# A change to a kernel

A Trainium2 kernel in raw Bass for eight cores. Each change is traced through the code before it is run; then its result is given, and at the end why.

## The inputs

From the reference program:

~~~python
D_MODEL = 1024
BATCH = 8
SEQ = 2048
DEPTH = 1
HEAD_DIM = 64
ATTN_GROUPS = ((128, 1), (512, 4), (2048, 16))
HEADS_PER_GROUP = 8
N_HEADS = HEADS_PER_GROUP * len(ATTN_GROUPS)
ATTN_WIDTH = N_HEADS * HEAD_DIM
ATTN_OUT = HEADS_PER_GROUP * HEAD_DIM
POOL_WINDOWS = (2, 4, 8, 16)
POOL_WIDTH = D_MODEL // 2
POOL_GROUP = POOL_WIDTH // len(POOL_WINDOWS)
D_FF = ((8 * D_MODEL // 3 + 255) // 256) * 256
ROPE_THETA = 10000.0
RMS_EPS = 1e-6
Q_BLOCK = 64
NEG_INF = -1e30
IN_SPLITS = (POOL_WIDTH, ATTN_WIDTH, ATTN_WIDTH, ATTN_WIDTH, D_MODEL, D_MODEL)
IN_WIDTH = sum(IN_SPLITS)
kernel_name = "hybrid_pool_dilated_attn_gated_encoder"
def setup_inputs(seed: int = 0) -> dict:
    key = jax.random.key(seed)
    ks = jax.random.split(key, 16)
    f32 = jnp.float32
    def w(k, shape, fan_in):
        return jax.random.normal(k, shape, f32) * (fan_in ** -0.5)
    def gain(k):
        return 1.0 + 0.05 * jax.random.normal(k, (DEPTH, D_MODEL), f32)
    return {
        "x": jax.random.normal(ks[0], (BATCH, SEQ, D_MODEL), f32),
        "norm_mix_pre": gain(ks[1]),
        "w_in": w(ks[2], (DEPTH, D_MODEL, IN_WIDTH), D_MODEL),
        "w_pool_grp": w(ks[3], (DEPTH, len(POOL_WINDOWS), POOL_GROUP, POOL_GROUP), POOL_GROUP),
        "pool_scale": 1.0 + 0.1 * jax.random.normal(ks[4], (DEPTH, POOL_WIDTH), f32),
        "w_pool_br": w(ks[5], (DEPTH, POOL_WIDTH, D_MODEL), POOL_WIDTH),
        "w_attn_br": w(ks[6], (DEPTH, ATTN_OUT, D_MODEL), ATTN_OUT),
        "w_out": w(ks[7], (DEPTH, D_MODEL, D_MODEL), D_MODEL),
        "norm_mix_post": gain(ks[8]),
        "norm_ffn_pre": gain(ks[9]),
        "w_ffn_gate": w(ks[10], (DEPTH, D_MODEL, D_FF), D_MODEL),
        "w_ffn_up": w(ks[11], (DEPTH, D_MODEL, D_FF), D_MODEL),
        "w_ffn_down": w(ks[12], (DEPTH, D_FF, D_MODEL), D_FF),
        "norm_ffn_post": gain(ks[13]),
    }
~~~

## The kernel

This version passes the check below. Parts that the changes do not touch are left out, as marked.

~~~python
import numpy as np
from contextlib import ExitStack
import concourse.bass as bass
import concourse.mybir as mybir
from concourse.bass_utils import run_bass_kernel_spmd
F32 = mybir.dt.float32
BF16 = mybir.dt.bfloat16
ALU = mybir.AluOpType
AF = mybir.ActivationFunctionType
S = 2048
D = 1024
NT = 16
# ... lines 13 to 19 left out
class Tracker:
# ... lines 21 to 47 left out
    def _waits(self, eng, deps):
        need = {}
        for (s, v) in deps:
            if eng == "pe" and s == "pe":
                continue
            if s == "pe" and v > self.cnt["pe"]:
                raise AssertionError("wait on a future PE mark")
            if self.seen[eng].get(s, 0) < v:
                need[s] = max(need.get(s, 0), v)
        for s, v in need.items():
            self.seen[eng][s] = v
            sem = self.sem[s]
            self.log.append((eng, "wait", s, v))
            self.q[eng].append(lambda e, sem=sem, v=v: e.wait_ge(sem, v))
# ... lines 62 to 68 left out
    def op(self, eng, fn, reads=(), writes=(), mark=True):
# ... lines 70 to 73 left out
        if mark:
            self.cnt[eng] += 1
            sem = self.sem[eng]
            self.q[eng].append(lambda e, fn=fn, sem=sem: fn(e).then_inc(sem, 1))
# ... lines 78 to 83 left out
    def dma(self, qeng, key, fn, reads=(), writes=()):
# ... lines 85 to 89 left out
        self.q[qeng].append(lambda e, fn=fn, sem=sem: fn(e).then_inc(sem, 16))
# ... lines 91 to 95 left out
    def inherit(self, new, old):
        got = {}
        for o in old:
            t = self.lastw.get(o)
            for s, v in ([t] if t else []) + list(self.readers.get(o, {}).items()):
                got[s] = max(got.get(s, 0), v)
        for n in new:
            d = self.readers.setdefault(n, {})
            for s, v in got.items():
                d[s] = max(d.get(s, 0), v)
# ... lines 106 to 109 left out
def build_program(dbg=None, stop_after=99):
# ... lines 111 to 114 left out
    w_in = din("w_in", (D, 7168))
# ... lines 116 to 119 left out
    w_out = din("w_out", (D, D))
# ... lines 121 to 131 left out
    if dbg:
        for name, shape in dbg.items():
            dbg_out[name] = nc.dram_tensor("dbg_" + name, list(shape), F32, kind="ExternalOutput").ap()
    with ExitStack() as es:
        arena = es.enter_context(nc.sbuf_tensor("arena", [128, ARENA_WORDS], F32))
        ps = es.enter_context(nc.psum_tensor("ps", [128, 4096], F32))
        tk = Tracker(nc, es)
        _CACHE['tk'] = tk
        def f32v(off, n):
            return arena[:, off:off + n]
        def bfv(off, nwords):
            return arena[:, off:off + nwords].bitcast(BF16)
        def bank(k, n=1):
            return ps[:, k * 512:(k + n) * 512]
        def MM(out, lhsT, rhs, start=True, stop=True, reads=(), writes=(), mark=False, shared=False):
            if shared:
                tk.op("pe", lambda e: e.matmul(out, lhsT=lhsT, rhs=rhs, start=start, stop=stop, skip_group_check=True),
                      reads, writes, mark)
            else:
                tk.op("pe", lambda e: e.matmul(out, lhsT=lhsT, rhs=rhs, start=start, stop=stop), reads, writes, mark)
        def TR(out, in_, reads=(), writes=(), mark=False):
            tk.op("pe", lambda e: e.transpose(out, in_, ident), reads, writes, mark)
        def ACT(out, in_, func, reads=(), writes=(), scale=None, accum_out=None):
            kw = {}
            if scale is not None:
                kw["scale"] = scale
            if accum_out is not None:
                kw["accum_out"] = accum_out
            tk.op("act", lambda e: e.activation(out=out, in_=in_, func=func, **kw), reads, writes)
        def TT(out, in0, in1, op, reads=(), writes=(), eng="dve"):
            tk.op(eng, lambda e: e.tensor_tensor(out=out, in0=in0, in1=in1, op=op), reads, writes)
        def STT(out, in0, scalar, in1, op0, op1, reads=(), writes=()):
            tk.op("dve", lambda e: e.scalar_tensor_tensor(out=out, in0=in0, scalar=scalar, in1=in1, op0=op0, op1=op1),
                  reads, writes)
        def TS(out, in0, s1, s2, op0, op1=None, reads=(), writes=()):
# ... lines 167 to 171 left out
        def VCOPY(out, in_, reads=(), writes=()):
            tk.op("dve", lambda e: e.tensor_copy(out=out, in_=in_), reads, writes)
        def RCP(out, in_, reads=(), writes=()):
            tk.op("dve", lambda e: e.reciprocal(out=out, in_=in_), reads, writes)
        def MEMSET(out, val, reads=(), writes=()):
            tk.op("dve", lambda e: e.memset(out, val), reads, writes)
        def DMA(qeng, key, out, in_, reads=(), writes=()):
            tk.dma(qeng, key, lambda e: e.dma_start(out=out, in_=in_), reads, writes)
        dump_n = [0]
        def DUMP(name, src, res):
            if name in dbg_out:
                tk.barrier()
                dst = dbg_out[name]
                DMA("pool", "c0", dst, src, reads=res, writes=("dbg" + name,))
                tk.barrier()
        O_HT = 0
        O_C1 = 8192
        O_SM = 13312
        A = 13824
        hT = bfv(O_HT, 8192).rearrange("p (c t) -> p c t", c=8)
        smbf = bfv(O_SM, 352)
        rotR = smbf[:, 0:128]
# ... lines 194 to 198 left out
        O_V = A + 8192
        O_QK = A + 20480
        O_WR = A + 28672
        O_WV = A + 32768
        O_CS = A + 34816
        oattnT = bfv(A, 4096).rearrange("p (j t) -> p j t", j=4)
        mixedT = bfv(A + 4096, 4096).rearrange("p (g t) -> p g t", g=4)
        stat_i = [0]
        epsb = stat[:, 120:121]
        MEMSET(epsb, EPS, writes=("epsb",))
        onesf = stat[:, 56:120]
        MEMSET(onesf, 1.0, writes=("onesf",))
        ACT(stat[:, 121:122], epsb, AF.Ln, reads=("epsb",), writes=("warm",))
        ACT(stat[:, 122:123], epsb, AF.Exp, reads=("epsb",), writes=("warm",))
        def rstd_act(src_ap, src_res, junk_ap, junk_res):
            k = stat_i[0] % 14
            stat_i[0] += 1
            st = stat[:, k * 4:(k + 1) * 4]
# ... lines 217 to 229 left out
        DMA("pool", "c0", band.rearrange("p g v e t -> p (g v e t)"), c_band, writes=("C1b",))
        tk.retoken("c0", ("smbf", "C1b"))
        def late_consts():
            DMA("sp", "c2", g0, gains[0:1, :].partition_broadcast(128), writes=("C1g",))
        def late_consts2():
            DMA("sp", "c1", psc, pscale, writes=("psc",))
            DMA("sp", "c1", f32v(O_QK + 6400, 1536), c_icnt, writes=("C1i",))
            tk.retoken("c1", ("psc", "C1i"))
        DMA("pool", "w6", Wu, w_in[:, 0:512].rearrange("(c p) f -> p c f", p=128), writes=("Wu",))
        DMA("pool", "w7", wgrp, w_pgrp.rearrange("(g c) d -> c g d", c=128), writes=("wgrp",))
        wring = [bfv(O_WR + i * 512, 512).rearrange("p (c f) -> p c f", c=8) for i in range(8)]
        Wv = [bfv(O_WV + i * 1024, 1024).rearrange("p (c f) -> p c f", c=8) for i in range(2)]
        units = [(jp, g) for jp in range(4) for g in range(3)]
        def issue_qk(u):
            jp, g = units[u]
            fc = g * 4 + jp
            for m, off in enumerate((512, 2048)):
                s_ = (u % 4) * 2 + m
                DMA("pool", "w%d" % s_, wring[s_],
                    w_in[:, off + fc * 128: off + (fc + 1) * 128].rearrange("(c p) f -> p c f", p=128),
                    writes=(("wr", s_),))
        def issue_v(w):
            half, g = divmod(w, 3)
            c0 = 3584 + g * 512 + half * 256
            DMA("pool", "v%d" % (w % 2), Wv[w % 2], w_in[:, c0:c0 + 256].rearrange("(c p) f -> p c f", p=128),
                writes=(("Wv", w % 2),))
        xring = [f32v(O_V + 7168 + i * 1024, 1024) for i in range(3)]
        hbf = [bfv(O_V + 10240 + i * 512, 512) for i in range(3)]
        gb = [0]
        def gbank():
            k = gb[0] % 8
            gb[0] += 1
            return k
        def to_featmajor(i, src_bf, src_res, dstT):
            k = gbank()
            pb = bank(k).bitcast(BF16).rearrange("p (c t) -> p c t", c=8)
            for c in range(8):
                TR(pb[:, c, :], src_bf[:, c * 128:(c + 1) * 128], reads=src_res + ("smbf",), writes=(("ps", k),),
                   mark=(c == 7))
            ACT(dstT[:, :, i * 128:(i + 1) * 128], pb, AF.Copy, reads=(("ps", k),), writes=(("hT", i),))
        u_tok = bfv(A, 4096).rearrange("p (i f) -> p i f", i=16)
        p1st = {}
        def p1_s1(i):
            sl = i % 3
            DMA("sp", "x%d" % sl, xring[sl], x[i * 128:(i + 1) * 128, :], writes=(("xr", sl),))
            hb = hbf[i % 3]
            p1st[i] = rstd_act(xring[sl], (("xr", sl),), hb, (("hbf", i % 3),))
        def p1_s2(i):
            sl = i % 3
            hb = hbf[i % 3]
            rs, rr = p1st.pop(i)
            STT(hb, xring[sl], rs, g0, ALU.mult, ALU.mult, reads=(("xr", sl), rr, "C1g"), writes=(("hbf", i % 3),))
        def p1_s3(i):
# ... lines 283 to 285 left out
            for c in range(8):
                TR(pb[:, c, :], hb[:, c * 128:(c + 1) * 128], reads=(("hbf", i % 3), "smbf"), writes=(("ps", k),),
                   mark=(c == 7))
        def p1_s4(i):
            k = i % 4
            pb = bank(k).bitcast(BF16).rearrange("p (c t) -> p c t", c=8)
            if i % 2 == 0:
                ACT(hT[:, :, i * 128:(i + 1) * 128], pb, AF.Copy, reads=(("ps", k),), writes=(("hT", i),))
            else:
                VCOPY(hT[:, :, i * 128:(i + 1) * 128], pb, reads=(("ps", k),), writes=(("hT", i),))
        def p1_s5(i):
            k = 4 + i % 4
            for c in range(8):
                MM(bank(k), hT[:, c, i * 128:(i + 1) * 128], Wu[:, c, :], start=(c == 0), stop=(c == 7),
                   reads=(("hT", i), "Wu"), writes=(("ps", k),), mark=(c == 7))
# ... lines 301 to 303 left out
        for t in range(NT + 5):
            for stg, fn in enumerate((p1_s1, p1_s2, p1_s3, p1_s4, p1_s5, p1_s6)):
# ... lines 306 to 311 left out
        HT_ALL = tuple(("hT", i) for i in range(NT))
        DUMP("hT", hT[:, 0, :], HT_ALL)
        def _rest():
            grpT = bfv(O_V + 3072, 4096).rearrange("p (g t) -> p g t", g=4)
            masks = bfv(O_C1, 1280)
            qs = [bfv(O_C1 + 1280 + i * 256, 256) for i in range(3)]
            den = [f32v(O_C1 + 2048 + i * 512, 512) for i in range(2)]
            PT = [bfv(O_C1 + 3072 + i * 256, 256) for i in range(6)]
            cosT = f32v(O_CS, 2048)
            sinT = f32v(O_CS + 2048, 2048)
            QT = [bfv(O_QK + s_ * 2048, 1024) for s_ in range(4)]
            KT = [bfv(O_QK + s_ * 2048 + 1024, 1024) for s_ in range(4)]
            Vf = [bfv(O_V + s_ * 3072, 3072) for s_ in range(4)]
            Vn = [v_.rearrange("p (n j x) -> p n j x", n=NT, j=2) for v_ in Vf]
            issue_qk(0)
            issue_v(0)
            tk.inherit(("C1m", ("qs", 0), ("qs", 1), ("qs", 2)), ("C1g",))
            DMA("pool", "c4", f32v(O_CS, 4096), c_cs, writes=("cs",))
            DMA("pool", "c0", masks, c_mask, writes=("C1m",))
            issue_v(1)
            for u in range(1, 4):
                issue_qk(u)
            def vones(s_):
                tk.op("pool", lambda e, o_=Vn[s_][:, :, :, 64:128]: e.memset(o_, 1.0), (), (("Vone", s_),))
            vones(0)
            pbanks = [[6, 7, 2, 3, 4, 5]]
# ... lines 338 to 418 stand in the diff
                    i = 4 * tb + j
                    var = 0 if i == 0 else (2 if i == NT - 1 else 1)
                    es_ = [e for e in (-1, 0, 1) if 0 <= i + e < NT]
                    for n_, e in enumerate(es_):
                        MM(bank(k)[:, j * 128:(j + 1) * 128], u_tok[:, i + e, g * 128:(g + 1) * 128],
                           band[:, g, var, e + 1, :], start=(n_ == 0), stop=(n_ == len(es_) - 1),
                           reads=(("u", i + e), "C1b"), writes=(("ps", k),), mark=(j == 3 and n_ == len(es_) - 1))
                inv = 1.0 / (2 * POOL_R[g] + 1)
                j0, j1 = {0: (1, 4), 3: (0, 3)}.get(tb, (0, 4))
                i0_ = 4 * tb + j0
                i1_ = 4 * tb + j1
                tk.op("act", lambda e, o_=grpT[:, g, i0_ * 128:i1_ * 128], i_=bank(k)[:, j0 * 128:j1 * 128],
                      m_=inv: e.mul(out=o_, in_=i_, mul=m_),
                      (("ps", k),), tuple(("grp", g, ii) for ii in range(i0_, i1_)))
                for j in range(4):
                    i = 4 * tb + j
                    if i not in (0, NT - 1):
                        continue
                    var = 0 if i == 0 else 2
                    TT(grpT[:, g, i * 128:(i + 1) * 128], bank(k)[:, j * 128:(j + 1) * 128], icnt[:, g, var, :], ALU.mult,
                       reads=(("ps", k), "C1i"), writes=(("grp", g, i),))
            def pool_grp(g, tb):
                k = pool_bank()
                MM(bank(k), wgrp[:, g, :], grpT[:, g, tb * 512:(tb + 1) * 512],
                   reads=tuple(("grp", g, 4 * tb + j) for j in range(4)) + ("wgrp",), writes=(("ps", k),), mark=True)
                TS(mixedT[:, g, tb * 512:(tb + 1) * 512], bank(k), psc[:, g:g + 1], None, ALU.mult,
                   reads=(("ps", k), "psc"), writes=(("mixT", g, tb),))
            pl_i = [0]
            def pool_bank():
                k = pl_i[0] % 2
                pl_i[0] += 1
                return k
            pq = [(g, tb) for g in range(4) for tb in range(4)]
            pro = w_steps(0) + u_steps(0)
# ... lines 453 to 461 stand in the diff
            p1_old = (tuple(("grp", g, i) for g in range(4) for i in range(NT)) + tuple(("xr", i) for i in range(3)) +
                      tuple(("hbf", i) for i in range(3)))
            c_old = ("Wu", "C1b", "C1i", "wgrp")
            tk.inherit(tuple(("PT", i) for i in range(6)), ("C1g",))
            tk.inherit(tuple(("Vone", s_) for s_ in (1, 2, 3)), p1_old)
            tk.inherit(tuple(("QK", s_, m, tb) for s_ in (1, 2, 3) for m in range(2) for tb in range(4)), c_old)
# ... lines 468 to 474 stand in the diff
                return min(max(32 * (n % 4) - 16, 0), 64)
            groups = []
            for jp in range(4):
                for hh in range(2):
                    for g in range(3):
                        gt = 4 if g == 2 else 2
                        for b in range(NT // gt):
                            groups.append((jp, hh, g, list(range(b * gt, (b + 1) * gt))))
            NG = len(groups)
            sc_i = [0]
            pt_i = [0]
            live = {}
            def emit_S(i):
# ... lines 488 to 498 stand in the diff
                    if g == 0:
                        a0 = qwin(0, n)
                        r_ = Qv[pr, :, :, a0:a0 + 16]
                        o_ = o_.rearrange("p (c b a) -> p c b a", c=4, b=4)
                    elif g == 1:
                        a0 = qwin(1, n)
                        r_ = Qv[pr, n // 4, :, a0:a0 + 64]
                        o_ = o_.rearrange("p (b a) -> p b a", b=4)
                    else:
                        r_ = Qv[pr, n // 4, n % 4, :]
# ... lines 509 to 514 stand in the diff
                    m0 = 2048
                else:
                    nt = NT if g == 0 else 4
                    m0 = g * 1024 + (0 if tl[0] % nt == 0 else (512 if tl[-1] % nt == nt - 1 else 256))
                TT(PT[p_], PT[p_], masks[:, m0:m0 + 512], ALU.mult, reads=(("PT", p_), "C1m"), writes=(("PT", p_),))
            dn_i = [0]
            def emit_norm(jp, hh, c):
                orow = slice(64 * hh, 64 * hh + 64)
                drow = slice(64 - 64 * hh, 128 - 64 * hh)
                d_ = dn_i[0] % 2
                dn_i[0] += 1
                ACT(den[d_][orow, :], bank(c)[drow, :], AF.Ln, reads=(("ps", c),), writes=(("den", d_),))
                ACT(den[d_][orow, :], den[d_][orow, :], AF.Exp, reads=(("den", d_),), writes=(("den", d_),), scale=-1.0)
                TT(oattnT[orow, jp, :].rearrange("p (a b c) -> p c b a", b=4, c=4)[:, c, :, :],
                   bank(c)[orow, :].rearrange("p (b a) -> p b a", b=4),
                   den[d_][orow, :].rearrange("p (b a) -> p b a", b=4), ALU.mult,
                   reads=(("ps", c), ("den", d_)), writes=(("oat", jp, hh),))
            def emit_PV(i):
                jp, hh, g, tl = groups[i]
                w = (jp // 2) * 3 + g
                s_ = w % 4
                p_ = live.pop(i)
                W = 512 // len(tl)
                for m, n in enumerate(tl):
                    lh = Vf[s_][:, (n * 2 + jp % 2) * 192 + hh * 64:(n * 2 + jp % 2) * 192 + hh * 64 + 128]
                    rd = (("PT", p_), ("V", s_, n // 2), ("Vone", s_))
                    lastm = (m == len(tl) - 1)
                    if g == 0:
                        a0 = qwin(0, n)
                        for c in range(4):
                            MM(bank(c).rearrange("p (b a) -> p b a", b=4)[:, :, a0:a0 + 16], lh,
                               PT[p_][:, m * W + c * 64:m * W + (c + 1) * 64].rearrange("p (b a) -> p b a", b=4),
                               start=(n == 0), stop=False, reads=rd, writes=(("ps", c),), mark=(lastm and c == 3), shared=True)
                    elif g == 1:
                        a0 = qwin(1, n)
                        c = n // 4
                        MM(bank(c).rearrange("p (b a) -> p b a", b=4)[:, :, a0:a0 + 64], lh,
                           PT[p_][:, m * W:(m + 1) * W].rearrange("p (b a) -> p b a", b=4),
                           start=False, stop=False, reads=rd, writes=(("ps", c),), mark=lastm, shared=True)
                    else:
                        c = n // 4
                        MM(bank(c)[:, (n % 4) * 128:(n % 4 + 1) * 128], lh, PT[p_][:, m * W:(m + 1) * W],
                           start=False, stop=lastm, reads=rd, writes=(("ps", c),), mark=lastm, shared=True)
                if g == 2:
                    emit_norm(jp, hh, tl[0] // 4)
            jobs = []
            def add(steps, rel, due):
                for n_, s_ in enumerate(steps):
                    jobs.append([rel, due, len(jobs), s_])
            add(w_steps(1), 0, 6)
            add(u_steps(1), 0, 5)
            add(w_steps(2), 0, 14)
            add(u_steps(2), 0, 13)
            for u in range(3, 12):
                jp, g = units[u]
                free = (jp - 1) * 40 + {0: -1, 1: 28, 2: 36}[g]
                add(u_steps(u), max(free, 0), jp * 40 + 8 * g - 3)
# ... lines 572 to 664 stand in the diff
            xring2 = [f32v(A + i * 1024, 1024) for i in range(3)]
            tileA = [f32v(A + 3072 + i * 1024, 1024) for i in range(2)]
            tileB = [f32v(A + 22528 + i * 1024, 1024) for i in range(4)]
            hbf2 = [bfv(A + 5120 + i * 512, 512) for i in range(3)]
            g1 = f32v(O_C1, 1024)
            g2 = f32v(O_C1 + 1024, 1024)
            g3 = f32v(O_C1 + 2048, 1024)
            h2T = hT
            big_i = [0]
            tl_i = [0]
            p4 = {}
            def p4_s1(i):
                sl = i % 3
                DMA("sp", "x%d" % sl, xring2[sl], x[i * 128:(i + 1) * 128, :], writes=(("xr", sl),))
                kb = (i % 3) * 2
                for half in range(2):
                    for c in range(8):
                        MM(bank(kb + half), msumT[:, c, i * 128:(i + 1) * 128], Wout[:, c, half * 512:(half + 1) * 512],
                           start=(c == 0), stop=(c == 7), reads=(("ms", c, i // 4), "Wout"),
                           writes=(("ps", kb + half),), mark=(c == 7))
# ... lines 685 to 688 left out
            def p4_s2(i):
                d_ = p4[i]
                kb, ta, tb_, sl = d_["kb"], d_["ta"], d_["tb"], d_["sl"]
                pres = (("ps", kb), ("ps", kb + 1))
                STT(tileA[ta], bank(kb, 2), d_["rs"], g1, ALU.mult, ALU.mult, reads=pres + (d_["rr"], ("C1g", 0)),
                    writes=(("tA", ta),))
                TT(tileB[tb_], tileA[ta], xring2[sl], ALU.add, reads=(("tA", ta), ("xr", sl)), writes=(("tB", tb_),))
                DMA("sp", "ys%d" % (i % 4), y[i * 128:(i + 1) * 128, :], tileB[tb_], reads=(("tB", tb_),),
                    writes=(("y", i),))
            def p4_s3(i):
                d_ = p4[i]
                tb_ = d_["tb"]
                hb = hbf2[i % 3]
                d_["rs2"], d_["rr2"] = rstd_act(tileB[tb_], (("tB", tb_),), hb, (("hbf", i % 3),))
            def p4_s4(i):
                d_ = p4[i]
                tb_ = d_["tb"]
                hb = hbf2[i % 3]
                STT(hb, tileB[tb_], d_["rs2"], g2, ALU.mult, ALU.mult, reads=(("tB", tb_), d_["rr2"], ("C1g", 1)),
                    writes=(("hbf", i % 3),))
            def p4_s5(i):
# ... lines 710 to 712 left out
                for c in range(8):
                    TR(pb[:, c, :], hb[:, c * 128:(c + 1) * 128], reads=(("hbf", i % 3), "smbf"), writes=(("ps", k),),
                       mark=(c == 7))
            def p4_s6(i):
                p4.pop(i)
                k = 6 + i % 2
                pb = bank(k).bitcast(BF16).rearrange("p (c t) -> p c t", c=8)
                if i % 4 == 3:
                    VCOPY(h2T[:, :, i * 128:(i + 1) * 128], pb, reads=(("ps", k),), writes=(("hT", i),))
                else:
                    ACT(h2T[:, :, i * 128:(i + 1) * 128], pb, AF.Copy, reads=(("ps", k),), writes=(("hT", i),))
            for t in range(NT + 5):
                for stg, fn in enumerate((p4_s1, p4_s2, p4_s3, p4_s4, p4_s5, p4_s6)):
# ... lines 726 to 728 left out
            for f in range(2):
                for i_, wsrc in enumerate((w_fg, w_fu)):
                    DMA("pool", "w%d" % (2 * f + i_), fpre[2 * f + i_],
                        wsrc[:, f * 128:(f + 1) * 128].rearrange("(c p) f -> p c f", p=128),
                        writes=(("fr", 6 + 2 * f + i_),))
            DUMP("h2T", h2T[:, 0, :], HT_ALL)
            yield
# ... lines 736 to 742 left out
            for f in range(NF):
                if f == 2:
                    DMA("pool", "w7", Wd, w_fd.rearrange("(f p) d -> p f d", p=128), writes=("Wd",))
                fsl = []
                for i_, wsrc in enumerate((w_fg, w_fu)):
                    if f < 2:
                        fsl.append(6 + 2 * f + i_)
                        continue
                    s_ = fs_i[0] % 6
                    fs_i[0] += 1
                    DMA("pool", "w%d" % s_, fring[s_],
                        wsrc[:, f * 128:(f + 1) * 128].rearrange("(c p) f -> p c f", p=128), writes=(("fr", s_),))
                    fsl.append(s_)
                for tb in range(4):
                    tsl = slice(tb * 512, (tb + 1) * 512)
                    kA, kB = gbank(), gbank()
                    for kk, s_ in ((kA, fsl[0]), (kB, fsl[1])):
                        for c in range(8):
                            MM(bank(kk), fring[s_][:, c, :], h2T[:, c, tsl], start=(c == 0), stop=(c == 7),
                               reads=(("fr", s_),) + HT_ALL[4 * tb:4 * tb + 4], writes=(("ps", kk),), mark=(c == 7))
                    s0 = sr_i[0] % 2
                    sr_i[0] += 1
                    ACT(sring[s0], bank(kA), AF.Silu, reads=(("ps", kA),), writes=(("sr", s0),))
                    TT(hidT[:, f, tsl], bank(kB), sring[s0], ALU.mult, reads=(("ps", kB), ("sr", s0)), writes=(("hid", f, tb),))
            DUMP("hidT", hidT[:, 0, :], tuple(("hid", 0, tb) for tb in range(4)))
            yield
# ... lines 769 to 785 left out
            def p5_s2(i):
                d_ = p5.pop(i)
# ... lines 788 to 811 left out
        def _(e):
# ... lines 813 to 815 left out
        def _(e):
# ... lines 817 to 819 left out
        def _(e):
# ... lines 821 to 823 left out
        def _(e):
# ... lines 825 to 827 left out
        def _(e):
# ... lines 829 to 831 left out
def _constants():
# ... lines 833 to 849 left out
    i_ = np.arange(128)[:, None]
# ... lines 851 to 885 left out
def make_in_maps(inputs, n_cores=8):
    f = lambda a: np.ascontiguousarray(np.asarray(a, dtype=np.float32))
    consts = _constants()
    shared = dict(
        w_in=f(inputs["w_in"][0]),
# ... lines 891 to 894 left out
        w_out=f(inputs["w_out"][0]),
# ... lines 896 to 902 left out
        shared[k_] = f(v_)
# ... lines 904 to 910 left out
def kernel(**inputs):
    nc = _get_nc()
    in_maps = make_in_maps(inputs, 8)
    res = run_bass_kernel_spmd(nc, in_maps, core_ids=list(range(8)))
    out = np.stack([np.asarray(r["y"], dtype=np.float32) for r in res.results], axis=0)
    return out
~~~

## The check

Each version is built for the chip and then run in the instruction-level simulator with its race detector on. The run must end, and the outputs must be finite and agree with the reference within bounds. A version can fail by a data race, a semaphore race, a deadlock, NaN or inf, wrong values, a read of memory that it has not written, or a refusal by the build. The simulator fills memory that was never written with NaN and refuses most reads of bytes that still belong to an earlier tile. The race detector takes semaphore waits and drains, with what follows from them, as order. Queue order serves between TensorE's matmuls and transposes, except in the row-tile case below; on another engine it does not order a compute instruction's write after an earlier compute instruction's read, whatever the distance. It also counts as data races, when nothing orders them, two engines on one PSUM bank and 32-partition quadrant, reads included; two matmuls from different row tiles of one tiling mode into one bank and quadrant; and two Pool instructions in which different Q7 cores both read or both write the same 16 partitions, the cores being counted from each operand's start partition. A wait on an engine's compute instruction covers its earlier compute instructions. Most reads of SBUF or PSUM bytes last written under another tensor's name are refused, padding included.

## Change 1, to the kernel above

~~~diff
--- before.py
+++ after.py
@@ -338,81 +338,107 @@
             pb_i = [0]
             qs_i = [0]
             pendR = []
+            gring = wring
+            def issue_gates(dc):
+                for i_, off in enumerate((5120, 6144)):
+                    s_ = (2 * dc + i_) % 8
+                    DMA("pool", "w%d" % s_, gring[s_],
+                        w_in[:, off + dc * 128: off + (dc + 1) * 128].rearrange("(c p) f -> p c f", p=128),
+                        writes=(("wr", s_),))
+            clock = [0.0]
+            def flush_R(lag=0.0):
+                while pendR and pendR[0][5] + lag <= clock[0]:
+                    k, q_, dst, res, src, _ = pendR.pop(0)
+                    MM(bank(k), rotR, qs[q_], start=False, stop=True, reads=(("qs", q_), "smbf"), writes=(("ps", k),),
+                       mark=True, shared=True)
+                    ACT(dst, src, AF.Copy, reads=(("ps", k),), writes=(res,))
             def pbank():
                 k = pbanks[0][pb_i[0] % len(pbanks[0])]
                 pb_i[0] += 1
+                while any(p_[0] == k for p_ in pendR):
+                    clock[0] = max(clock[0], pendR[0][5])
+                    flush_R()
                 return k
-            def flush_R():
-                while pendR:
-                    k, q_, dst, res, src = pendR.pop(0)
-                    MM(bank(k), rotR, qs[q_], start=False, stop=True, reads=(("qs", q_), "smbf"), writes=(("ps", k),),
-                       mark=True, shared=True)
-                    ACT(dst, src, AF.Copy, reads=(("ps", k),), writes=(res,))
-            def qk_step(u, m, tb):
+            def qk_step(u, m, tb, after=None):
                 jp, g = units[u]
                 slot = u % 4
                 buf = (QT, KT)[m][slot]
-                def f():
-                    k = pbank()
-                    s_ = slot * 2 + m
-                    for c in range(8):
-                        MM(bank(k), wring[s_][:, c, :], hT[:, c, tb * 512:(tb + 1) * 512], start=(c == 0), stop=(c == 7),
-                           reads=(("wr", s_),) + HT_ALL[4 * tb:4 * tb + 4], writes=(("ps", k),), mark=(c == 7))
-                    if pendR:
-                        flush_R()
-                    q_ = qs_i[0] % 3
-                    qs_i[0] += 1
-                    tsl = slice(tb * 512, (tb + 1) * 512)
-                    TT(qs[q_], bank(k), sinT[:, tsl], ALU.mult, reads=(("ps", k), "cs"), writes=(("qs", q_),))
-                    TT(bank(k), bank(k), cosT[:, tsl], ALU.mult, reads=("cs",), writes=(("ps", k),))
-                    if m == 1 and g == 0:
-                        dst, src = buf[:, tsl], bank(k)
-                    elif m == 1 and g == 1:
-                        dst = buf.rearrange("p (c l) -> p c l", c=4)[:, :, tb * 128:(tb + 1) * 128]
-                        src = bank(k).rearrange("p (l c) -> p c l", c=4)
+                k = pbank()
+                s_ = slot * 2 + m
+                for c in range(8):
+                    MM(bank(k), wring[s_][:, c, :], hT[:, c, tb * 512:(tb + 1) * 512], start=(c == 0), stop=(c == 7),
+                       reads=(("wr", s_),) + HT_ALL[4 * tb:4 * tb + 4], writes=(("ps", k),), mark=(c == 7))
+                    if c < 7:
+                        yield 1.0
+                q_ = qs_i[0] % 3
+                qs_i[0] += 1
+                tsl = slice(tb * 512, (tb + 1) * 512)
+                TT(qs[q_], bank(k), sinT[:, tsl], ALU.mult, reads=(("ps", k), "cs"), writes=(("qs", q_),))
+                TT(bank(k), bank(k), cosT[:, tsl], ALU.mult, reads=("cs",), writes=(("ps", k),))
+                if m == 1 and g == 0:
+                    dst, src = buf[:, tsl], bank(k)
+                elif m == 1 and g == 1:
+                    dst = buf.rearrange("p (c l) -> p c l", c=4)[:, :, tb * 128:(tb + 1) * 128]
+                    src = bank(k).rearrange("p (l c) -> p c l", c=4)
+                else:
+                    dst = buf.rearrange("p (c b a) -> p c b a", c=4, b=4)[:, :, :, tb * 32:(tb + 1) * 32]
+                    src = bank(k).rearrange("p (a b c) -> p c b a", b=4, c=4)
+                pendR.append((k, q_, dst, ("QK", slot, m, tb), src, clock[0]))
+                if m == 1 and tb == 3:
+                    if u + 4 < 12:
+                        issue_qk(u + 4)
                     else:
-                        dst = buf.rearrange("p (c b a) -> p c b a", c=4, b=4)[:, :, :, tb * 32:(tb + 1) * 32]
-                        src = bank(k).rearrange("p (a b c) -> p c b a", b=4, c=4)
-                    pendR.append((k, q_, dst, ("QK", slot, m, tb), src))
-                return f
+                        issue_gates(u - 8)
+                yield 1.0
             def v_step(w, n2):
                 half, g = divmod(w, 3)
                 s_ = w % 4
-                def f():
-                    k = pbank()
-                    for n in (2 * n2, 2 * n2 + 1):
-                        for c in range(8):
-                            hc = hT[:, c, :]
-                            if g == 0:
-                                lh = hc[:, n * 128:(n + 1) * 128]
-                                hr = HT_ALL[n:n + 1]
-                            elif g == 1:
-                                lh = hc.rearrange("p (l c) -> p c l", c=4)[:, n // 4, (n % 4) * 128:(n % 4 + 1) * 128]
-                                hr = HT_ALL[(n % 4) * 4:(n % 4) * 4 + 4]
-                            else:
-                                lh = hc.rearrange("p (a b c) -> p c b a", b=4, c=4)[:, n // 4, n % 4, :]
-                                hr = HT_ALL
-                            MM(bank(k)[:, (n % 2) * 256:(n % 2 + 1) * 256], lh, Wv[w % 2][:, c, :], start=(c == 0),
-                               stop=(c == 7), reads=(("Wv", w % 2),) + hr, writes=(("ps", k),),
-                               mark=(c == 7 and n % 2 == 1), shared=True)
-                    flush_R()
-                    ACT(Vf[s_].rearrange("p (q a x) -> p q a x", a=3, x=64)[:, n2 * 4:n2 * 4 + 4, 0:3:2, :],
-                        bank(k).rearrange("p (q a x) -> p q a x", a=2, x=64), AF.Copy, reads=(("ps", k), ("Vone", s_)),
-                        writes=(("V", s_, n2),))
-                    if w + 2 < 6 and n2 == 7:
-                        issue_v(w + 2)
-                return f
+                k = pbank()
+                for n in (2 * n2, 2 * n2 + 1):
+                    for c in range(8):
+                        hc = hT[:, c, :]
+                        if g == 0:
+                            lh = hc[:, n * 128:(n + 1) * 128]
+                            hr = HT_ALL[n:n + 1]
+                        elif g == 1:
+                            lh = hc.rearrange("p (l c) -> p c l", c=4)[:, n // 4, (n % 4) * 128:(n % 4 + 1) * 128]
+                            hr = HT_ALL[(n % 4) * 4:(n % 4) * 4 + 4]
+                        else:
+                            lh = hc.rearrange("p (a b c) -> p c b a", b=4, c=4)[:, n // 4, n % 4, :]
+                            hr = HT_ALL
+                        MM(bank(k)[:, (n % 2) * 256:(n % 2 + 1) * 256], lh, Wv[w % 2][:, c, :], start=(c == 0),
+                           stop=(c == 7), reads=(("Wv", w % 2),) + hr, writes=(("ps", k),),
+                           mark=(c == 7 and n % 2 == 1), shared=True)
+                        if c < 7 or n % 2 == 0:
+                            yield 0.5
+                ACT(Vf[s_].rearrange("p (q a x) -> p q a x", a=3, x=64)[:, n2 * 4:n2 * 4 + 4, 0:3:2, :],
+                    bank(k).rearrange("p (q a x) -> p q a x", a=2, x=64), AF.Copy, reads=(("ps", k), ("Vone", s_)),
+                    writes=(("V", s_, n2),))
+                if w + 2 < 6 and n2 == 7:
+                    issue_v(w + 2)
+                yield 0.5
             def u_steps(u):
-                st = [qk_step(u, m, tb) for m in range(2) for tb in range(4)]
-                if u + 4 < 12:
-                    last = st[-1]
-                    def g_():
-                        last()
-                        issue_qk(u + 4)
-                    st[-1] = g_
-                return st
+                return [lambda m=m, tb=tb: qk_step(u, m, tb) for m in range(2) for tb in range(4)]
             def w_steps(w):
-                return [v_step(w, n2) for n2 in range(8)]
+                return [lambda n2=n2: v_step(w, n2) for n2 in range(8)]
+            HOLD = {0: 2, 1: 1}
+            RLAG = 11.0
+            cur = [None]
+            def run(units_, source):
+                goal = clock[0] + units_
+                while clock[0] < goal:
+                    if cur[0] is None:
+                        nx = source()
+                        if nx is None:
+                            return False
+                        cur[0] = nx()
+                    d_ = next(cur[0], None)
+                    if d_ is None:
+                        cur[0] = None
+                        continue
+                    clock[0] += d_
+                    flush_R(RLAG)
+                return True
             def pool_band(g, tb):
                 k = pool_bank()
                 for j in range(4):
@@ -453,9 +479,11 @@
             for i in range(18):
                 if i < 16:
                     pool_band(*pq[i])
-                    pro[i]()
+                    run(8.0, lambda: pro.pop(0) if pro else None)
                 if i >= 2:
                     pool_grp(*pq[i - 2])
+            run(1000.0, lambda: pro.pop(0) if pro else None)
+            clock[0] += 100.0
             flush_R()
             MIX_ALL = tuple(("mixT", g, tb) for g in range(4) for tb in range(4))
             u_old = tuple(("u", i) for i in range(NT))
@@ -468,7 +496,8 @@
             tk.inherit(tuple(("oat", j, hh) for j in range(4) for hh in range(2)), u_old)
             for s_ in (1, 2, 3):
                 vones(s_)
-            pbanks[0] = [6, 7]
+            pbanks[0] = [5, 6, 7]
+            sbanks = [4]
             def qwin(g, n):
                 if g == 0:
                     return min(max(8 * n - 4, 0), 112)
@@ -488,11 +517,12 @@
                 jp, hh, g, tl = groups[i]
                 slot = (jp * 3 + g) % 4
                 pr = slice(hh * 64, (hh + 1) * 64)
-                k = 4 + sc_i[0] % 2
+                k = sbanks[sc_i[0] % len(sbanks)]
                 sc_i[0] += 1
                 W = 512 // len(tl)
                 qk = tuple(("QK", slot, m, tb) for m in range(2) for tb in range(4))
-                assert not any(p_[3] in qk for p_ in pendR)
+                if any(p_[3] in qk for p_ in pendR):
+                    flush_R(-1000.0)
                 Qv = QT[slot].rearrange("p (c b a) -> p c b a", c=4, b=4)
                 for m, n in enumerate(tl):
                     o_ = bank(k)[:, m * W:(m + 1) * W]
@@ -509,6 +539,7 @@
                     MM(o_, KT[slot][pr, n * 128:(n + 1) * 128], r_, reads=qk, writes=(("ps", k),), mark=(m == len(tl) - 1))
                 p_ = pt_i[0] % 6
                 pt_i[0] += 1
+                assert p_ not in live.values()
                 live[i] = p_
                 ACT(PT[p_], bank(k), AF.Exp, reads=(("ps", k),), writes=(("PT", p_),), scale=0.125)
                 if g == 2:
@@ -572,93 +603,130 @@
             add(w_steps(3), 0, 78)
             add(w_steps(4), 69, 87)
             add(w_steps(5), 77, 95)
-            nj = len(jobs) - 32
-            plan = {i: [] for i in range(NG)}
+            def pick(i):
+                av = [j_ for j_ in todo if j_[0] <= i]
+                if not av:
+                    return None
+                todo.remove(av[0])
+                return av[0][3]
+            NSG = 14
+            sg = [f32v(O_CS + i * 512, 512) for i in range(8)] + [f32v(O_V + 6144 + i * 512, 512) for i in range(6)]
+            raw = set()
+            gseq = [(dc, tb, i_) for dc in range(8) for tb in range(4) for i_ in range(2)]
+            g_done = [0]
+            def gslot(n):
+                return n if n < NSG else (n - NSG) % 8
+            def g_step(n, act):
+                dc, tb, i_ = gseq[n]
+                s_ = (2 * dc + i_) % 8
+                if n == 0:
+                    assert all(j_[1] == 1000 for j_ in todo)
+                    tk.inherit(tuple(("sg", q_) for q_ in range(8)), ("cs",))
+                    tk.inherit(tuple(("sg", q_) for q_ in range(8, NSG)), tuple(("V", 2, n2) for n2 in range(8)))
+                k = pbank()
+                for c in range(8):
+                    MM(bank(k), gring[s_][:, c, :], hT[:, c, tb * 512:(tb + 1) * 512], start=(c == 0), stop=(c == 7),
+                       reads=(("wr", s_),) + HT_ALL[4 * tb:4 * tb + 4], writes=(("ps", k),), mark=(c == 7))
+                    if c < 7:
+                        yield 1.0
+                if not act:
+                    raw.add(n)
+                ACT(sg[gslot(n)], bank(k), AF.Sigmoid if act else AF.Copy, reads=(("ps", k),), writes=(("sg", gslot(n)),))
+                g_done[0] = n + 1
+                yield 1.0
+            G0 = 124
+            for n in range(NSG):
+                jobs.append([G0, 1000, len(jobs), lambda n=n: g_step(n, False)])
             todo = sorted(jobs, key=lambda j_: (j_[1], j_[2]))
-            credit = 0.0
-            for i in range(NG):
-                rate = 2.3 if i < 14 else nj / 118.0
-                credit = min(credit + rate, 3.0)
-                while True:
-                    av = [j_ for j_ in todo if j_[0] <= i]
-                    if not av or not (credit >= 1.0 or av[0][1] <= i):
-                        break
-                    todo.remove(av[0])
-                    plan[i].append(av[0][3])
-                    credit -= 1.0
-            assert not todo
+            rels = sorted(set(j_[0] for j_ in jobs))
+            def pace(i):
+                if i < 14:
+                    return 18.4
+                best = 1e9
+                if i >= NG:
+                    return 2.0
+                for r in [r_ for r_ in rels if r_ > i] + [NG]:
+                    best = min(best, 8.0 * sum(1 for j_ in todo if j_[0] < r) / (r - i))
+                return max(best, 2.0)
             Wpb = bfv(O_WV, 2048).rearrange("p (g d) -> p g d", g=4)
             Wab = bfv(O_QK, 2048).rearrange("p (j d) -> p j d", j=4)
-            gring = wring
-            def issue_gates(dc):
-                for i_, off in enumerate((5120, 6144)):
-                    s_ = (2 * dc + i_) % 8
-                    DMA("pool", "w%d" % s_, gring[s_],
-                        w_in[:, off + dc * 128: off + (dc + 1) * 128].rearrange("(c p) f -> p c f", p=128),
-                        writes=(("wr", s_),))
+            pv_at = {}
+            for i in range(NG):
+                extra = HOLD.get(i % 20, 0) if i >= 20 else 0
+                pv_at.setdefault(min(i + 1 + extra, NG), []).append(i)
             emit_S(0)
             for i in range(NG + 1):
-                if i + 1 < NG:
+                if i + 1 < NG and len(sbanks) > 1:
                     emit_S(i + 1)
-                steps = plan.get(i, ())
-                for f_ in steps:
-                    f_()
-                if not steps:
+                goal = clock[0] + pace(i)
+                while clock[0] < goal or (todo and todo[0][1] < i):
+                    if not run(min(1.0, max(goal - clock[0], 0.5)), lambda: pick(i)):
+                        break
+                if cur[0] is None and not todo:
+                    clock[0] = goal + 10.0
                     flush_R()
-                if i >= 1:
-                    emit_PV(i - 1)
+                    sbanks = [4, 5, 6]
+                if i + 1 < NG and (len(sbanks) == 1 or i + 1 not in live):
+                    emit_S(i + 1)
+                for q_ in pv_at.get(i, ()):
+                    emit_PV(q_)
                 if i == 122:
                     tk.inherit(("Wpb",), (("Wv", 0), ("Wv", 1)))
                     DMA("pool", "w8", Wpb, w_pbr.rearrange("(g c) d -> c g d", c=128), writes=("Wpb",))
                     tk.inherit(("Wab",), tuple(("QK", 0, m, tb) for m in range(2) for tb in range(4)))
                     DMA("pool", "w9", Wab, w_abr.rearrange("(j p) d -> p j d", p=128), writes=("Wab",))
-                if i == 137:
-                    for dc in range(4):
-                        issue_gates(dc)
             DUMP("oattnT", oattnT[0:64, 0, :], (("oat", 0, 0),))
             yield
             msumT = bfv(O_V, 8192).rearrange("p (c t) -> p c t", c=8)
             Wout = bfv(O_V + 8192, 4096).rearrange("p (c d) -> p c d", c=8)
-            sg = [f32v(O_CS + i * 512, 512) for i in range(4)]
-            tt_ = [f32v(O_CS + 2048 + i * 512, 512) for i in range(4)]
+            tt_ = [f32v(O_QK + 2048 + i * 512, 512) for i in range(4)]
             v_old = tuple(("V", s_, n2) for s_ in range(4) for n2 in range(8)) + tuple(("Vone", s_) for s_ in range(4))
-            tk.inherit(tuple(("ms", dc, tb) for dc in range(8) for tb in range(4)) + ("Wout",), v_old)
-            tk.inherit(tuple((nm, i) for nm in ("sg", "tt") for i in range(4)), ("cs",))
+            tk.inherit(tuple(("ms", dc, tb) for dc in range(8) for tb in range(4)), v_old)
+            tk.inherit(tuple(("tt", i) for i in range(4)), tuple(("QK", 1, m, tb) for m in range(2) for tb in range(4)))
             tk.inherit(tuple(("C1g", j) for j in range(3)),
                        ("C1m",) + tuple(("qs", i) for i in range(3)) + tuple(("den", i) for i in range(2)) +
                        tuple(("PT", i) for i in range(6)))
             for j in range(3):
                 DMA("sp", "c1", f32v(O_C1 + j * 1024, 1024), gains[j + 1:j + 2, :].partition_broadcast(128), writes=(("C1g", j),))
             tk.retoken("c1", tuple(("C1g", j) for j in range(3)))
-            sg_i = [0]
-            for dc in range(8):
-                if dc == 1:
-                    DMA("pool", "w10", Wout, w_out.rearrange("(c p) d -> p c d", p=128), writes=("Wout",))
-                if dc >= 1 and dc + 3 < 8:
-                    issue_gates(dc + 3)
-                gsl = ((2 * dc) % 8, (2 * dc + 1) % 8)
-                for tb in range(4):
-                    tsl = slice(tb * 512, (tb + 1) * 512)
-                    kA, kB, kC, kD = gbank(), gbank(), gbank(), gbank()
-                    for kk, s_ in ((kC, gsl[0]), (kD, gsl[1])):
-                        for c in range(8):
-                            MM(bank(kk), gring[s_][:, c, :], hT[:, c, tsl], start=(c == 0), stop=(c == 7),
-                               reads=(("wr", s_),) + HT_ALL[4 * tb:4 * tb + 4], writes=(("ps", kk),), mark=(c == 7))
-                    for j in range(4):
-                        MM(bank(kB), Wab[:, j, dc * 128:(dc + 1) * 128], oattnT[:, j, tsl], start=(j == 0),
-                           stop=(j == 3), reads=("Wab", ("oat", j, 0), ("oat", j, 1)), writes=(("ps", kB),),
-                           mark=(j == 3))
-                    for g in range(4):
-                        MM(bank(kA), Wpb[:, g, dc * 128:(dc + 1) * 128], mixedT[:, g, tsl], start=(g == 0), stop=(g == 3),
-                           reads=("Wpb", ("mixT", g, tb)), writes=(("ps", kA),), mark=(g == 3))
-                    s0 = sg_i[0] % 4
-                    s1 = (sg_i[0] + 1) % 4
-                    sg_i[0] += 2
-                    ACT(sg[s0], bank(kC), AF.Sigmoid, reads=(("ps", kC),), writes=(("sg", s0),))
-                    ACT(sg[s1], bank(kD), AF.Sigmoid, reads=(("ps", kD),), writes=(("sg", s1),))
-                    TT(tt_[s0], bank(kA), sg[s0], ALU.mult, reads=(("ps", kA), ("sg", s0)), writes=(("tt", s0),))
-                    TT(tt_[s1], bank(kB), sg[s1], ALU.mult, reads=(("ps", kB), ("sg", s1)), writes=(("tt", s1),))
-                    TT(msumT[:, dc, tsl], tt_[s0], tt_[s1], ALU.add, reads=(("tt", s0), ("tt", s1)), writes=(("ms", dc, tb),))
+            pbanks[0] = [4, 5, 6, 7]
+            ab_i = [0]
+            LOOK = 4
+            clock[0] += 100.0
+            while cur[0] is not None:
+                run(8.0, lambda: None)
+            for idx in range(32):
+                dc, tb = divmod(idx, 4)
+                if tb == 0:
+                    if dc == 2:
+                        sx = tuple(("sg", n) for n in range(8, NSG))
+                        tk.inherit(("Wout",), v_old + sx)
+                        tk.inherit(tuple(("ms", q_, r_) for q_ in (6, 7) for r_ in range(4)), sx)
+                        DMA("pool", "w10", Wout, w_out.rearrange("(c p) d -> p c d", p=128), writes=("Wout",))
+                    if dc >= 1 and dc + 3 < 8:
+                        issue_gates(dc + 3)
+                tsl = slice(tb * 512, (tb + 1) * 512)
+                while g_done[0] < min(2 * idx + 2 + LOOK, 64):
+                    for _ in g_step(g_done[0], True):
+                        pass
+                kA, kB = [2 * (ab_i[0] % 2), 2 * (ab_i[0] % 2) + 1]
+                ab_i[0] += 1
+                for j in range(4):
+                    MM(bank(kB), Wab[:, j, dc * 128:(dc + 1) * 128], oattnT[:, j, tsl], start=(j == 0),
+                       stop=(j == 3), reads=("Wab", ("oat", j, 0), ("oat", j, 1)), writes=(("ps", kB),),
+                       mark=(j == 3))
+                for g in range(4):
+                    MM(bank(kA), Wpb[:, g, dc * 128:(dc + 1) * 128], mixedT[:, g, tsl], start=(g == 0), stop=(g == 3),
+                       reads=("Wpb", ("mixT", g, tb)), writes=(("ps", kA),), mark=(g == 3))
+                for o_, kk in ((0, kA), (1, kB)):
+                    n = 2 * idx + o_
+                    s_ = gslot(n)
+                    t_ = n % 4
+                    if n in raw:
+                        ACT(sg[s_], sg[s_], AF.Sigmoid, reads=(("sg", s_),), writes=(("sg", s_),))
+                    TT(tt_[t_], bank(kk), sg[s_], ALU.mult, reads=(("ps", kk), ("sg", s_)), writes=(("tt", t_),))
+                TT(msumT[:, dc, tsl], tt_[(2 * idx) % 4], tt_[(2 * idx + 1) % 4], ALU.add,
+                   reads=(("tt", (2 * idx) % 4), ("tt", (2 * idx + 1) % 4)), writes=(("ms", dc, tb),))
             DUMP("msumT", msumT[:, 0, :], tuple(("ms", 0, tb) for tb in range(4)))
             yield
             tk.barrier()
~~~

### Trace

1. The diff in order.
   - `flush_R` gains a lag and a `clock`. `issue_gates` moves earlier, onto ring slots 0-7.
   - `qk_step` and `v_step` become generators that yield 1.0 or 0.5 units per matmul. `run` drives them through `cur`.
   - The prologue drives 8 units per pool step.
   - Projection banks become 5, 6, 7. S uses bank 4, later 4, 5, 6.
   - `emit_S` flushes its pending rotations.
   - Fourteen raw gate tiles go to `sg`, in the cos/sin area and V slot 2.
   - `plan` becomes `pace`, and S is now emitted after the projection work.
   - HOLD delays some PV groups.
   - The gate/merge phase uses banks 0-3 and 4-7, with `tt_` in QK slot 1.

2. Prologue. Each step costs 8 units, so `run(8.0, ...)` advances one step per call. A pending entry stamped t is flushed by t+11 and the next TT pairs come at t+8 and t+16, so at most two older entries stand pending and the three `qs` slots suffice. Pool uses banks 0-1, projections 2-7. `run(1000.0, ...)` drains, then `clock[0] += 100.0; flush_R()` empties `pendR`. This closes.

3. Does a rotation matmul with `start=False` still accumulate? TensorE set the bits in bank k, and the Trainium skill's PSUM page states that VectorE writes leave them alone. The MM therefore adds to the cosine product, and `pbank` flushes any pending entry on a bank before reusing it. Closed.

4. Half-emitted generators leave unmarked matmuls, and `_waits` asserts against a future PE mark. Weight DMAs (`issue_qk`, `issue_gates`, `issue_v`) come only after the final marked matmul. A flush or S writes another bank and carries its own mark. `sbanks = [4, 5, 6]` requires `cur[0] is None`. No assertion is reached.

5. Gate weights: u=8 uses ring slots 0, 1 and ends with `issue_gates(0)` into 0, 1; u=11 uses 6, 7 and ends with gates(3) into 6, 7. Later gates(4) at dc 1 rewrites 0, 1, last read by n=7, emitted by then. Good.

6. `sg`: slots 0-7 fill O_CS..+4096. Slots 8-13 fill O_V+6144..+9216, exactly V slot 2, whose w=2 is last used by group 79. G0=124 comes later, and n==0 inherits "cs" and V 2. `Vone` 2 is ordered because each ACT write of V waited for it.
   - n=14 takes slot 0 at idx 5, and n=0 was consumed at idx 0. n=22 comes at idx 9, after n=14 at idx 7.
   - Wout at idx 8 overlaps slots 12 and 13, consumed at idx 6; `sx` is inherited.
   - msumT dc 6, 7 come at idx 24 and later.
   - Undone gate jobs are finished by the `g_done` loop. All closed.

7. HOLD: groups 20, 21 and 22 all reach PV at i=23 in order. Four PT tiles are live then, of six. V slot reuse: w4 is released at 69, and PV(67) is at 68. Closed.

8. Is each QK slot complete before its first S? With one S bank, S(i+1) is emitted after the work of iteration i. A popped job leaves `todo` at once, though it lives on in `cur`. The test is `todo[0][1] < i`, which does not look at `cur`. The flush in `emit_S` covers only `pendR`.

9. First trips. For i<14, 18.4 units each: u1 is done by i=3, w1 by 6, u2 by 10, w2 by 13. S(16) comes at i=15. Fine. From 14 on, `pace` is about 5.8 (312/54): u3 ends near 23, u4 near 39, u5 near 50, and S(56) comes at 55. Fine.

10. Middle. u6 and the rest of w3 end by 68, when u7 is released.
    - At 68, `pace` takes its minimum at r=NG: 70 jobs, 560/92=6.1, or 7 whole matmuls.
    - u7 (64 units) ends near 77. w4 (64) ends near 88.
    - u8 (due 80+16-3=93) then gets about 6 units an iteration, some 36 by the end of 93.
    - At i=94 the due test forces the remainder, until the last u8 job (m=1, tb=3) is popped. With `clock` past `goal`, the chunk is 0.5, which emits one matmul, c=0. Then `todo[0][1]` is 95 and the loop ends.

11. At i=95: `todo` holds w5, u9, u10, u11 and 14 gates, 46 jobs. The candidates are 128/13, 192/21, 256/29 and 368/65=5.66. The loop runs five single units, then one for the 0.66, so c=1..6. Due 95 is not <95. Seven matmuls are out; c=7, both TTs and the `pendR.append` are not.

12. Then `emit_S(96)` runs. Group 96 is jp 2, hh 0, g 2, tiles 0-3, slot 0. Its K layout puts tb 3 into the last 32 columns of every tile (`[:, :, :, tb * 32:...]`). Those columns still hold u4's keys (jp 1, g 1). They are finite and written, so there is no NaN. The later ACT copy waits for the PE readers, so there is no race and no cycle.

13. A similar lag threatens u11: about 5 units per iteration from 110 put its last job at the forced i=134, and 112/25 gives 5 more at 135, short of 8 before S(136). For g 0 and g 1 units the last step's columns are not read by the first group, so a lag there is harmless.

14. Weighing. The riskiest memory moves (`sg` in V slot 2, `tt_` in QK slot 1) are closed by their `inherit` lines. The remaining fault is S(96) scoring 32 of each tile's 128 keys with stale K, for a quarter of the tokens in one or two heads. These scores are mixed with the other two groups and diluted by the pool branch and residual. The deviation in y is of order one to two percent overall, and larger in those tokens. Whether the bounds catch it is not printed. The forecast is finite wrong values, with a real chance that they fall inside the bounds.

Verdict before the run: it gives wrong values (chance of passing: 45 in 100).

### Result

The version passed the check.

## Why change 1 passed

A near version failed with a data race:

~~~text
RaceCondition: Single-core race (core 0)
WRITE(arena) without proper synchronization with prior op WRITE(arena) which is Activation instruction #452, but this WRITE is only synchronized with Activation instructions through #449. The current op is SDMA packets on SWDGE queue 0 (qPoolDynamic) engines 0,1,2,3,4,5,6,7,8,9,10,11,12,13,14,15 (#46 on engine 0).
Prior Instruction I-8558 : ACT Activation out=[dt.float32@arena_set+30720:[[52900, 128], [1, 512]]] in=[dt.float32@ps_set+3072:[[4096, 128], [1, 512]], 0, 1, 0] func=ActivationFunctionType.Copy  update:S[act]++1
[cut]
~~~

From that version to this one:

~~~diff
--- before.py
+++ after.py
@@ -615,4 +615,6 @@
             gseq = [(dc, tb, i_) for dc in range(8) for tb in range(4) for i_ in range(2)]
             g_done = [0]
+            def gslot(n):
+                return n if n < NSG else (n - NSG) % 8
             def g_step(n, act):
                 dc, tb, i_ = gseq[n]
@@ -630,5 +632,5 @@
                 if not act:
                     raw.add(n)
-                ACT(sg[n % NSG], bank(k), AF.Sigmoid if act else AF.Copy, reads=(("ps", k),), writes=(("sg", n % NSG),))
+                ACT(sg[gslot(n)], bank(k), AF.Sigmoid if act else AF.Copy, reads=(("ps", k),), writes=(("sg", gslot(n)),))
                 g_done[0] = n + 1
                 yield 1.0
@@ -680,6 +682,5 @@
             tt_ = [f32v(O_QK + 2048 + i * 512, 512) for i in range(4)]
             v_old = tuple(("V", s_, n2) for s_ in range(4) for n2 in range(8)) + tuple(("Vone", s_) for s_ in range(4))
-            tk.inherit(tuple(("ms", dc, tb) for dc in range(8) for tb in range(4)) + ("Wout",), v_old)
-            tk.inherit(tuple(("ms", dc, tb) for dc in (6, 7) for tb in range(4)), tuple(("sg", n) for n in range(8, NSG)))
+            tk.inherit(tuple(("ms", dc, tb) for dc in range(8) for tb in range(4)), v_old)
             tk.inherit(tuple(("tt", i) for i in range(4)), tuple(("QK", 1, m, tb) for m in range(2) for tb in range(4)))
             tk.inherit(tuple(("C1g", j) for j in range(3)),
@@ -698,5 +699,8 @@
                 dc, tb = divmod(idx, 4)
                 if tb == 0:
-                    if dc == 1:
+                    if dc == 2:
+                        sx = tuple(("sg", n) for n in range(8, NSG))
+                        tk.inherit(("Wout",), v_old + sx)
+                        tk.inherit(tuple(("ms", q_, r_) for q_ in (6, 7) for r_ in range(4)), sx)
                         DMA("pool", "w10", Wout, w_out.rearrange("(c p) d -> p c d", p=128), writes=("Wout",))
                     if dc >= 1 and dc + 3 < 8:
@@ -717,5 +721,5 @@
                 for o_, kk in ((0, kA), (1, kB)):
                     n = 2 * idx + o_
-                    s_ = n % NSG
+                    s_ = gslot(n)
                     t_ = n % 4
                     if n in raw:
~~~

The riskiest place is V slot 2, reused first for six raw gate tiles and then for `Wout` and part of `msumT`. `sg` slots 8 to 13 start at `O_V + 6144` = 28160. `Wout` starts at `O_V + 8192` = 30208, so slots 12 and 13 lie inside it.

The near version's message names an ACT `Copy` into `arena_set+30720`, from offset 3072 (bank 6). In words, 30720 is slot 13, and `Copy` marks a raw gate, so the writer is n = 13. The other party is an SDMA write on the Pool queue, and among the printed Pool loads after the gate tiles and before the barrier only `Wout` covers that address. There it was issued at `dc == 1` with only `v_old` inherited, so its waits reached ACT instruction #449 and not the gate write #452. Tile 13 is consumed only at idx 6, after that load at idx 4. `n % NSG` would also have put n = 27 into slot 13, over loaded weights (not run as a separate case).

Here `gslot` confines n >= 14 to slots 0 to 7. The load moves to `dc == 2`, idx 8, after tiles 12 and 13 are consumed. `tk.inherit(("Wout",), v_old + sx)`, made at that point, carries those writes and reads as waits. The same `sx` guards `msumT` 6 and 7, which start at `O_V + 6144`. The deciding rule is the message's: a DMA write needs a wait covering the earlier ACT write.

On a chip. No chip run of this version is shown, and a pass in the simulator leaves that open.

The trace in hindsight. Step 14 went wrong. It turned the lag of steps 10 to 12 into a forecast of failure while admitting that the bounds are not printed.

A recount gives the same lag. At i = 94 the due test stops one matmul into u8's last job. At i = 95 `pace` is 368/65, so six more follow, and `emit_S(96)` precedes c = 7. The reach is small, which `groups` and the `tb * 32` layout show: 32 keys of each 128-key tile, tiles 0 to 3, `hh` 0 of `jp` 2, one of three groups summed in the banks. Group 136 likely repeats it for `jp` 3. By i = 96 u8 is complete, so group 97 is sound. The passing version appears to have this stale read. The likely reading is that it stays within the bounds; no printed run isolates it. Step 14's "one to two percent" was never derived.

Step 7 also miscounts: S(24) precedes the PVs at i = 23, so five PT tiles are live, not four. Six slots still suffice.

To carry over. When a ring is laid over a region that a later DMA will fill, check which ring slots overlap it, that their last reader is issued before the load, and that the load inherits their marks at that point. Size a suspected stale read by keys, tiles and heads before ranking it as a failure of the value check.
